# A change to a kernel

A Trainium2 kernel in raw Bass. Each change is traced through the code before it is run; then its result is given, and at the end why.

## The inputs

From the reference program:

~~~python
D_MODEL = 1024
BATCH = 1
SEQ = 256
DEPTH = 1
GRID_W = 64
CTX_LEN = 256
N_MIXERS = 2
CONV_WIDTH = 3
GLA_HEADS = 4
GLA_DK_TOT = D_MODEL // 2
GLA_DV_TOT = D_MODEL
GLA_DK = GLA_DK_TOT // GLA_HEADS
GLA_DV = GLA_DV_TOT // GLA_HEADS
GLA_GATE_RANK = 16
GLA_TAU = 16.0
GLA_CHUNK = 64
D_FF = -(-8 * D_MODEL // (3 * 256)) * 256
N_ADA = 6
EPS = 1e-6
DEPTH_2 = 2
D_FF_2 = 2816
N_NORMS = 6
HEAD_DIM = 64
CONV_CH = 512
CONV_K = 31
SWA_HQ = 8
SWA_HKV = 2
SWA_G = SWA_HQ // SWA_HKV
WINDOW = 128
BLK = 128
FOX_H = 16
AB_IN = 2 * CONV_CH + SWA_HQ * HEAD_DIM + 2 * SWA_HKV * HEAD_DIM
AB_OUT = CONV_CH + SWA_HQ * HEAD_DIM
FOX_IN = 3 * FOX_H * HEAD_DIM + FOX_H
FOX_OUT = FOX_H * HEAD_DIM
NEG = -1e30
_drawn_inputs = setup_inputs
def setup_inputs(seed=0):
    out = dict(first_inputs(seed))
    for name, value in second_inputs(seed + 1).items():
        if name != "x":
            out[name + "_2"] = value
    return out
def setup_inputs(seed=0):
    import zlib
    import numpy as np
    out = dict(_drawn_inputs(seed))
    spreads = {}
    factors = {'norm1_g': 3.016, 'norm2_g': 6.493, 'conv_ln_b_2': 2.976}
    for name, (base, spread) in spreads.items():
        noise = np.random.default_rng([zlib.crc32(name.encode()), seed]).standard_normal(out[name].shape)
        drawn = base * np.exp(spread * noise) if base else spread * noise
        out[name] = __import__('jax').numpy.asarray(drawn.astype(out[name].dtype))
    for name, factor in factors.items():
        out[name] = (out[name] * factor).astype(out[name].dtype)
    return out
~~~

## The kernel

This version passes the check below. Parts that the changes do not touch are left out, as marked.

~~~python
from contextlib import ExitStack
import concourse.bass as bass
from concourse import mybir
ALU = mybir.AluOpType
ACT = mybir.ActivationFunctionType
F32 = mybir.dt.float32
F32R = mybir.dt.float32r
AX_X = mybir.AxisListType.X
P = 128
SEQ = 256
TOKT = SEQ // P
D = 1024
KT = D // P
EPS = 1e-6
NEG = -1e30
SLOT = 2048
NSLOT = 3
# ... lines 18 to 32 left out
CONV, FFN0, FFN1, AB, FFN2, FFN3, FOX, FFN4 = range(8)
UNITS = {CONV: 16, AB: 11, FOX: 16}
BASE = {}
_n = 0
for _s in range(8):
    BASE[_s] = _n
    _n += UNITS.get(_s, FFN_UNITS)
TOTAL = _n
C_CONVW, C_CB, C_LNG, C_LNB, C_PRE = 0, 24, 28, 32, 36
# ... lines 42 to 46 left out
HALF = D // 2
QUARTER = D // 4
# ... lines 49 to 53 left out
NORMED = (CONV, FFN0, AB, FOX)
FOLDED = (FFN1, FFN2, FFN3, FFN4)
# ... lines 56 to 58 left out
def xn_count(s, t):
    return 2 * NORMED.index(s) + t + 1
# ... lines 61 to 63 left out
STAT_Y = 18
# ... lines 65 to 67 left out
LATE = [BASE[s] + 1 for s in range(FFN0, FFN4 + 1)]
def gain_column(n):
    for i, s in enumerate(FOLDED):
        o = n - BASE[s]
# ... lines 72 to 75 left out
def block_program(nc, out, **w):
# ... lines 77 to 85 left out
    def ffn_weights(s):
# ... lines 87 to 90 left out
        layer, half = {FFN1: (0, 0), FFN2: (0, 1), FFN3: (1, 0), FFN4: (1, 1)}[s]
# ... lines 92 to 94 left out
    def norm_row(layer, i):
        return w["norm_g_2"][layer, i:i + 1, :].to_broadcast([P, D])
    PRE_ROW = {FFN1: (0, 0), AB: (0, 2), FFN2: (0, 4), FFN3: (1, 0), FOX: (1, 2), FFN4: (1, 4)}
    POST_ROW = {FFN1: (0, 1), AB: (0, 3), FFN2: (0, 5), FFN3: (1, 1), FOX: (1, 3), FFN4: (1, 5)}
    with ExitStack() as ctx:
        def sb(name, shape, dt=F32):
            return ctx.enter_context(nc.sbuf_tensor(name, shape, dt))
        def sem(name):
            return ctx.enter_context(nc.semaphore(name))
        ps = ctx.enter_context(nc.psum_tensor("ps", [P, 8, 512], F32))
        raw = sb("raw", [P, NSLOT, SLOT])
        w_hi = sb("w_hi", [P, NSLOT, SLOT], F32R)
        w_lo = sb("w_lo", [P, NSLOT, SLOT], F32R)
        x = sb("x_sb", [P, TOKT, D])
        tmp = sb("tmp", [P, TOKT, D])
        xn = sb("xn", [P, TOKT, D])
        xT_hi = sb("xT_hi", [P, KT, SEQ], F32R)
        xT_lo = sb("xT_lo", [P, KT, SEQ], F32R)
        yT_hi = sb("yT_hi", [P, KT, SEQ], F32R)
        yT_lo = sb("yT_lo", [P, KT, SEQ], F32R)
        act_pair = sb("act_pair", [P, 2 * TOKT, FCH])
        sil = act_pair[:, 0:TOKT, :]
        hid = act_pair[:, TOKT:2 * TOKT, :]
        hT_hi = sb("hT_hi", [P, 2, SEQ], F32R)
        hT_lo = sb("hT_lo", [P, 2, SEQ], F32R)
        rows = sb("rows", [P, 4, D])
        ident = sb("ident", [P, P])
        ones = sb("ones", [P, P])
        upper = sb("upper", [P, P])
        par_rows = sb("par_rows", [P, 2, P])
        par = sb("par", [P, N_PAR])
        cw31 = sb("cw31", [P, P])
        mask32 = sb("mask32", [P, 32])
        cond = sb("cond", [P, KT])
        eps = sb("eps", [P, 1])
# ... lines 130 to 135 stand in the diff
        zf_raw = sb("zf_raw", [P, KT, FOX_H])
        cT = sb("cT", [P, SEQ])
        arena = sb("arena", [P, 11776])
        def part(at, *shape):
            n = 1
            for k in shape:
                n *= k
            assert at + n <= 11776
# ... lines 144 to 149 left out
        rows_flat = rows[:, :, :].rearrange("p r d -> p (r d)")
        quarter_raw = [[part(4096 * q + 2048 * a, 4, 2, QUARTER) for a in range(2)] for q in range(2)]
        quarter_raw.append([rows_flat[:, 2048 * a:2048 * a + 2048].rearrange("p (k s c) -> p k s c", k=4, s=2) for a in range(2)])
        quarter_raw.append([b[:, :, :].rearrange("p t (u s c) -> p (t u) s c", u=2, s=2) for b in (tmp, xn)])
        ada_v_raw = part(0, 2, 2, D)
        ada_p_raw = [part(4096, 2, D), xn[:, :, :]]
        ada_acc = part(6144, D)
        mod_raw = [ada_v_raw[:, 0, :, :], ada_v_raw[:, 1, :, :], rows[:, 2:4, :], tmp[:, :, :]]
        half_sum = act_pair[:, 0:TOKT, :].rearrange("p t c -> p (t c)")
        scale2_sum = act_pair[:, TOKT:2 * TOKT, :].rearrange("p t c -> p (t c)")
        cond_rows = part(11296, P)[0:KT, :]
        cond32 = part(11424, KT, 32)
        sel = part(11680, 3)
        gate_c = part(7168, CCT, SEQ)
        u_pad = part(8192, CCT, SEQ // GRID_W, GRID_W + 2)
        conv_acc = part(9248, CCT, SEQ)
        conv_y = part(10272, CCT, SEQ)
        xnT = part(9248, KT, SEQ)
        alibi = part(0, SWA_HQ, 384)
        rep = part(3072, 4, CCT, REP_W)
        sig = part(7616, TOKT, CONV_CH)
        acc31 = part(7616, CCT, SEQ)
        p_ab = part(8640, 2, 2, 384)
        pT_ab = part(10176, 2, 2, 384)
        ln_y = part(8640, TOKT, CONV_CH)
        ab_y = part(10176, CCT, SEQ)
        ab_rows = rows[:, 2:4, :].rearrange("p a d -> p (a d)")
# ... lines 177 to 181 left out
        tap_w = [b[:, :, :].rearrange("p t d -> p (t d)").rearrange("p (m g c) -> p m g c", m=TAPM // 2, g=CG)
                 for b in (xn, tmp)]
        q_fox = part(0, KT, SEQ)
        k_fox = part(2048, KT, SEQ)
        decay = part(4096, FOX_H, 384)
        zf_hi, zf_lo = [v[:, 4:8, :].rearrange("p k c -> p (k c)").rearrange("p (k c) -> p k c", k=KT) for v in (yT_hi, yT_lo)]
        zf_4 = part(7168, 4, SEQ)
        pT_fox = part(10240, 2, 2, 384)
        v_fox = tmp
        p_fox = xn[:, :, :].rearrange("p t d -> p (t d)")[:, 0:1536].rearrange(
            "p (b h s) -> p b h s", b=2, h=2)
        q_of = {AB: q_ab, FOX: q_fox}
        p_of = {AB: p_ab, FOX: p_fox}
        pT_of = {AB: pT_ab, FOX: pT_fox}
        landed = [sem(f"landed{i}") for i in range(NSLOT)]
        hi_ready = sem("hi_ready")
        hi_piece = sem("hi_piece")
        raw_done = sem("raw_done")
        w_used = sem("w_used")
        x_landed = [sem(f"x_landed{i}") for i in range(TOKT)]
        par_landed = sem("par_landed")
        quarter_landed = [[sem(f"quarter_landed{q}{a}") for a in range(2)] for q in range(4)]
        part_landed = [sem(f"part_landed{i}") for i in range(NSLOT)]
        part_hi = sem("part_hi")
        part_lo = sem("part_lo")
        xnT_first = sem("xnT_first")
        rest_landed = sem("rest_landed")
        half_ps = sem("half_ps")
# ... lines 210 to 228 left out
        ada_p_landed = [sem(f"ada_p_landed{i}") for i in range(2)]
        ada_p_bias = sem("ada_p_bias")
        ada_p_done = sem("ada_p_done")
        ada_ps = sem("ada_ps")
        ada_row_a = sem("ada_row_a")
        ada_row_v = sem("ada_row_v")
        tap_cleared = sem("tap_cleared")
        g2_row_landed = sem("g2_row_landed")
# ... lines 237 to 242 stand in the diff
        x_rstd = sem("x_rstd")
        x_mid = sem("x_mid")
        gained = sem("gained")
        gain_sq = sem("gain_sq")
        both_sq = sem("both_sq")
        gain_ok = sem("gain_ok")
        t_done = sem("t_done")
        x_new = sem("x_new")
# ... lines 251 to 309 left out
        def slot_of(n):
            return n % NSLOT
        def weight_count(n):
            return n + 1
# ... lines 314 to 317 left out
        def y_unit(b):
            return BASE[b] + UNITS.get(b, FFN_UNITS) - 1
        first_item = {AB: 0, FOX: 4}
        out_kt = {AB: 4, FOX: 0}
# ... lines 322 to 329 left out
        def ffn_index(s):
            return (FFN0, FFN1, FFN2, FFN3, FFN4).index(s)
        block = ctx.enter_context(nc.Block())
        @block.sync
        def _(sp):
            def load(n, j, dst_src):
# ... lines 336 to 338 left out
                for dst, src in dst_src:
                    sp.dma_start(dst, src).then_inc(landed[slot_of(n)], 16)
            def columns(n, wd, k0, c0, width, kts=4):
                dst = raw[:, slot_of(n), 0:kts * width].rearrange("p (k c) -> p k c", k=kts)
                h = kts // 2
                return [(dst[:, i:i + h, :], wd[:, k0 + i:k0 + i + h, c0:c0 + width]) for i in (0, h)]
            def pair_rows(n, wd, k):
                dst = raw[:, slot_of(n), :].rearrange("p (k c) -> p k c", k=2)
                return [(dst[:, i:i + 1, :], wd[:, bass.ds(k + i, 1), :]) for i in range(2)]
            def up_unit(n, gate, up, k0, c0):
                dst = raw[:, slot_of(n), :].rearrange("p (k h c) -> p k h c", k=4, h=2)
                return [(dst[:, :, i, :], wd[:, k0:k0 + 4, bass.ds(c0, FCH)]) for i, wd in enumerate((gate, up))]
            def load_rows(s):
# ... lines 352 to 354 left out
                post = w["final_g"].rearrange("(a d) -> a d", a=1).to_broadcast([P, D]) if s == FFN0 \
                    else norm_row(*POST_ROW[s])
                sp.dma_start(rows[:, 1, :], post).then_inc(rows_landed, 16)
                if s + 1 in NORMED:
                    sp.dma_start(rows[:, 0, :], norm_row(*PRE_ROW[s + 1])).then_inc(rows_landed, 16)
# ... lines 360 to 377 left out
            def load_mod(q):
# ... lines 379 to 383 left out
                sp.dma_start(mod_raw[q % 4], ada_w[:, k:k + 2, section * D:(section + 1) * D]).then_inc(mod_landed[q % 4], 16)
# ... lines 385 to 392 left out
            def load_part(i, a):
# ... lines 394 to 397 left out
                sp.dma_start(dst, src).then_inc((landed if a else part_landed)[slot_of(n + i)], 16)
# ... lines 399 to 422 left out
            sp.dma_start(rows[:, 0, :], w["norm2_g"].to_broadcast([P, D])).then_inc(g2_row_landed, 16)
# ... lines 424 to 435 left out
            sp.dma_start(zf_raw[:, :, :], fox_in[:, :, 3 * D:3 * D + FOX_H]).then_inc(misc_landed, 16)
# ... lines 437 to 484 left out
        def _(pe):
# ... lines 486 to 525 left out
            def first_units(s, banks):
# ... lines 527 to 537 left out
                fresh_lo(s, n, 0, 1, banks[1]).then_inc(w_used, 1)
            def second_unit(s, bank):
                fresh_hi(s, BASE[s] + 1, 1, 1, bank)
                fresh_lo(s, BASE[s] + 1, 1, 1, bank).then_inc(w_used, 1)
# ... lines 542 to 561 left out
            def ffn(s):
# ... lines 563 to 567 left out
                def chunk(n_a, j_hid, j, first):
# ... lines 569 to 571 left out
                    up_part(n_a, 0, 1, j).then_inc(w_used, 1)
                    turn_hid(s, j_hid)
                    up_part(n_a + 1, 4, 0, j).then_inc(up_tok0, 1)
                    up_part(n_a + 1, 4, 1, j).then_inc(w_used, 1)
                    pe.wait_ge(hT_ok, NCH * f + j_hid + 1)
                    down_part(n_a + 2, hT_hi, hT_lo, 0, 0, first, False, j)
                    down_part(n_a + 2, hT_hi, hT_lo, 0, 1, first, False, j).then_inc(w_used, 1)
# ... lines 579 to 588 left out
                up_part(last - 3, 0, 1).then_inc(w_used, 1)
                turn_hid(s, NCH - 2)
                up_part(last - 2, 4, 0).then_inc(up_tok0, 1)
                up_part(last - 2, 4, 1).then_inc(w_used, 1)
# ... lines 593 to 601 left out
                down_part(last, yT_hi, yT_lo, 0, 0, False, True).then_inc(y_tok0, 1)
                down_part(last - 1, hT_hi, hT_lo, 0, 1, False, False).then_inc(w_used, 1)
# ... lines 604 to 606 left out
                down_part(last, yT_hi, yT_lo, 0, 1, False, True, ks=(1,)).then_inc(w_used, 1)
                if s + 1 in NORMED:
                    keep_warm(WARM_NORMED)
            def channel_ks(i, bank, u, hi, lo, k):
# ... lines 611 to 615 left out
                if k == 3:
                    mm.then_inc(w_used, 1)
# ... lines 618 to 621 left out
            def channel_part(i, k):
# ... lines 623 to 625 left out
                if k == 3:
                    pe.wait_ge(raw_done, weight_count(i))
# ... lines 628 to 667 left out
            def pair_part(n, h, bank):
# ... lines 669 to 674 left out
                if h == 1:
                    mm.then_inc(w_used, 1)
# ... lines 677 to 774 left out
            for i, tk in ((0, 0), (0, 1), (1, 0), (1, 1), (2, 0), (3, 0), (2, 1), (3, 1)):
                pe.wait_ge(yT_ok, i // 2 + 1)
                mm = down_part(n + 12 + i, yT_hi, yT_lo, 2 * i, tk, i == 0, i == 3)
                if tk:
                    mm.then_inc(w_used, 1)
                elif i == 3:
                    mm.then_inc(y_tok0, 1)
# ... lines 782 to 795 left out
            token_part(n + 2, 0, 7, 1).then_inc(w_used, 1)
# ... lines 797 to 802 left out
            token_part(n + 3, 1, 7, 1).then_inc(w_used, 1)
# ... lines 804 to 811 left out
            mm.then_inc(w_used, 1)
# ... lines 813 to 868 left out
            down_part(n + 7, yT_hi, yT_lo, 4, 1, True, False).then_inc(w_used, 1)
            down_part(n + 8, yT_hi, yT_lo, 6, 1, False, False).then_inc(w_used, 1)
            pe.wait_ge(yT_ok, 3)
            down_part(n + 9, yT_hi, yT_lo, 0, 0, False, False)
            down_part(n + 10, yT_hi, yT_lo, 2, 0, False, True).then_inc(y_tok0, 1)
            down_part(n + 9, yT_hi, yT_lo, 0, 1, False, False).then_inc(w_used, 1)
            down_part(n + 10, yT_hi, yT_lo, 2, 1, False, True, ks=(0,))
            turn_x(FFN2, 0)
            down_part(n + 10, yT_hi, yT_lo, 2, 1, False, True, ks=(1,)).then_inc(w_used, 1)
            ffn(FFN2)
            ffn(FFN3)
            n = BASE[FOX]
            def value_part(u, t):
                mm = token_part(n + u, u % 2, 4 + 2 * (u // 2) + t, t)
                if t == 1:
                    mm.then_inc(w_used, 1)
# ... lines 885 to 888 left out
            def distance_rows(quad):
# ... lines 890 to 892 left out
                for i in (2 * quad, 2 * quad + 1):
                    for g in range(2):
                        h = 2 * i + g
                        r = slice(32 * (h % 4), 32 * (h % 4) + FOX_H)
# ... lines 897 to 899 left out
            first_units(FOX, (4, 5))
            pe.wait_ge(xT_ok, 4 * FOX + 4)
# ... lines 902 to 923 left out
            def out_part(u, t, ks=(0, 1)):
# ... lines 925 to 928 left out
                if t == 1:
                    mm.then_inc(w_used, 1)
                elif u == 15:
                    mm.then_inc(y_tok0, 1)
# ... lines 933 to 938 left out
            for i in range(FOX_H // 2):
                if i:
                    turn_probs(FOX, i - 1)
                pe.wait_ge(evac_a, EVAC_AB + 2 + 2 * (i // 2 + 1))
                scores(FOX, i)
                half(2 * i + 1)
                if i:
                    head_outputs(FOX, i - 1)
                half(2 * i + 2)
            turn_probs(FOX, 7)
            out_part(14, 1, ks=(0,))
            head_outputs(FOX, 7)
# ... lines 951 to 958 left out
        def _(act):
# ... lines 960 to 964 left out
            def split(n, j=0, wait_used=True):
                v = weight_count(n) - 1
                if n >= TOTAL:
                    return
                act.wait_ge(landed[slot_of(n)], landed_count(n) + 32 * j if isinstance(j, int) else j * 32 + landed_count(n))
                if not (isinstance(j, int) and v + NSLOT * j < NSLOT):
                    act.wait_ge(w_used, v - NSLOT + 1 + NSLOT * j)
                g = gain_column(n)
                if g is None:
                    act.activation(w_hi[:, slot_of(n), :], raw[:, slot_of(n), :], ACT.Copy).then_inc(hi_ready, 1)
                else:
                    for k in range(4):
                        c = slice(k * 512, (k + 1) * 512)
                        a = act.activation(w_hi[:, slot_of(n), c], raw[:, slot_of(n), c], ACT.Copy, scale=par[:, g + k:g + k + 1])
                    a.then_inc(hi_ready, 1)
            def quarter(n, k):
                if k == 0:
                    act.wait_ge(landed[slot_of(n)], landed_count(n))
                    act.wait_ge(w_used, weight_count(n) - NSLOT)
                g = gain_column(n)
                c = slice(k * 512, (k + 1) * 512)
                act.activation(w_hi[:, slot_of(n), c], raw[:, slot_of(n), c], ACT.Copy,
                               scale=1.0 if g is None else par[:, g + k:g + k + 1]).then_inc(hi_ready if k == 3 else hi_piece, 1)
            def square_root(c, src, junk, sq, std, count, less=0):
                act.activation(junk, src, ACT.Square, scale=D ** -0.5, accum_out=stat[:, 0, c:c + 1]).then_inc(sq, 1)
                act.wait_ge(sq, count - less)
                act.activation(stat[:, 1, c:c + 1], stat[:, 0, c:c + 1], ACT.Sqrt, bias=eps[:, 0:1]).then_inc(std, 1)
# ... lines 992 to 999 stand in the diff
                for h in range(2):
                    act.wait_ge(xT_ps, 4 * s + 2 * t + h + 1)
                    if s == FFN0:
                        for k in range(4):
                            a = act.activation(xT_hi[:, 4 * h + k, t * P:(t + 1) * P], ps[:, turn_bank(s, t, h), k * P:(k + 1) * P],
                                               ACT.Identity, bias=mod[:, 0, 4 * h + k:4 * h + k + 1])
                    else:
                        a = act.activation(xT_hi[:, 4 * h:4 * h + 4, t * P:(t + 1) * P],
                                           ps[:, turn_bank(s, t, h), :].rearrange("p (k c) -> p k c", k=4), ACT.Copy)
                    a.then_inc(xT_hi_ok, 1)
            def between(b, func=None):
                s = b + 1
                def before(t):
                    act.wait_ge(x_new, x_count(b, t, 1))
                    root_x(x_event(s), t)
# ... lines 1015 to 1017 left out
                def summed_square(t):
                    c = 2 * FINAL_EVENT + t
                    act.wait_ge(x_mid, 2 * t + 2)
                    act.activation(tmp[:, t, :], x[:, t, :], ACT.Square, scale=D ** -0.5,
                                   accum_out=stat[:, 0, c:c + 1]).then_inc(x_sq, 1)
                def gained_square(t):
# ... lines 1024 to 1026 left out
                    act.activation(tmp[:, t, :], xn[:, t, :], ACT.Square, scale=D ** -0.5,
                                   accum_out=stat[:, 0, c:c + 1]).then_inc(gain_sq, 1)
                n = BASE[s] + 1 if s < 8 else None
                if b == CONV:
                    act.wait_ge(ada_row_a, 2)
                    before(0)
                    for k in range(4):
                        quarter(n, k)
                    turned_hi(s, 0)
                    before(1)
                    split(n + 1)
                    turned_hi(s, 1)
                elif s in NORMED:
                    after(0)
                    for k in range(3):
                        quarter(n, k)
                    before(0)
                    after(1)
                    turned_hi(s, 0)
                    quarter(n, 3)
                    before(1)
                    split(n + 1)
                    turned_hi(s, 1)
                elif s in FOLDED:
                    if b > FFN0:
                        after(0)
                    for k in range(2):
                        quarter(n, k)
                    turned_hi(s, 0)
                    for k in (2, 3):
                        quarter(n, k)
                    if b > FFN0:
                        after(1)
                        before(0)
                        split(n + 1)
                        turned_hi(s, 1)
                        before(1)
                    else:
# ... lines 1065 to 1072 left out
                        act.activation(stat[:, 1, f:f + 2], stat[:, 0, f:f + 2], ACT.Sqrt, bias=eps[:, 0:1]).then_inc(x_std, 2)
                        act.wait_ge(both_sq, 1)
                        act.activation(stat[:, 1, c:c + 2], stat[:, 2, c:c + 2], ACT.Sqrt).then_inc(x_std, 2)
# ... lines 1076 to 1078 left out
                if func is not None:
                    warm_up(func)
            def ffn(s):
                f, n = ffn_index(s), BASE[s]
                v = weight_count(n)
                def gates(j):
                    for t in range(TOKT):
                        if t == 0:
                            act.wait_ge(up_tok0, NCH * f + 1 + j)
                        else:
                            act.wait_ge(w_used, v + 1 if isinstance(j, int) and j == 0 else v + 3 * j)
                        c = 2 * x_event(s) + t
                        act.activation(sil[:, t, :], ps[:, t, 0:FCH], ACT.Silu,
                                       scale=stat[:, 2, c:c + 1] if s in FOLDED else 1.0).then_inc(sil_done, 1)
# ... lines 1093 to 1109 left out
                def gate_row(h):
                    act.wait_ge(ada_ps, 4 + h)
                    act.activation(rows[:, 2, h * 512:(h + 1) * 512], ps[:, 3, :], ACT.Copy).then_inc(ada_row_a, 1)
# ... lines 1113 to 1118 left out
                warm_up(ACT.Sqrt)
# ... lines 1120 to 1123 left out
            act.dma_start(par_rows[C_B1:C_B1 + 16, 0, :], w["ada_b"][:, 0:2 * D].rearrange("l (r q) -> (l r) q", q=P)).then_inc(par_landed, 16)
# ... lines 1125 to 1128 left out
            warm_up(ACT.Sqrt)
# ... lines 1130 to 1140 left out
            n = BASE[CONV]
# ... lines 1142 to 1144 left out
            def split_part(i, a):
                act.wait_ge((landed if a else part_landed)[slot_of(i)], 16 * (i // NSLOT + 1))
                if i >= NSLOT and a == 0:
                    act.wait_ge(w_used, weight_count(i) - NSLOT)
                c = slice(1024 * a, 1024 * a + 1024)
                act.activation(w_hi[:, slot_of(i), c], raw[:, slot_of(i), c], ACT.Copy).then_inc(hi_ready if a else part_hi, 1)
            def modulated_hi(b):
                act.wait_ge(mod_ok, b + 1)
                for k in (2 * b, 2 * b + 1):
                    a = act.activation(xT_hi[:, k, :], xnT[:, k, :], ACT.Identity, scale=mod[:, 1, k:k + 1], bias=mod[:, 0, k:k + 1])
# ... lines 1155 to 1177 left out
            def gate_out(h):
                act.wait_ge(w_used, weight_count(n + (7 if h else 3)))
# ... lines 1180 to 1183 left out
            def middle_taps(h):
                act.wait_ge(evac_v, 3 if h else 1)
                for c in range(CCT):
                    wt = C_CONVW + KT + 4 * h + c
                    act.activation(conv_acc[:, c, :].rearrange("p (r c) -> p r c", r=4), u_pad[:, c, :, 1:1 + GRID_W], ACT.Copy,
                                   scale=par[:, wt:wt + 1]).then_inc(tap_first, 1)
# ... lines 1190 to 1210 left out
            act.activation(rows[:, 1, :], ps[:, 0:2, :].rearrange("p b n -> p (b n)"), ACT.Copy).then_inc(ada_row_a, 1)
# ... lines 1212 to 1241 left out
            def conv_out(c):
                act.wait_ge(conv_pe, 2 * (c // 2) + 2)
                act.activation(acc31[:, c, :], ps[:, 6 + c // 2, (c % 2) * SEQ:(c % 2 + 1) * SEQ], ACT.Identity,
                               bias=par[:, C_CB + c:C_CB + c + 1]).then_inc(conv_done, 1)
            def queries_out(u):
                act.wait_ge(w_used, weight_count(n + u))
# ... lines 1248 to 1251 left out
            act.wait_ge(w_used, weight_count(n + 1))
# ... lines 1253 to 1260 left out
            act.wait_ge(w_used, weight_count(n + 4))
# ... lines 1262 to 1288 left out
            warm_up(ACT.Sqrt)
            for t in range(TOKT):
                act.wait_ge(ln_stat, t + 1)
                act.activation(zf[:, 7, 8 * t + 2:8 * t + 3], zf[:, 7, 8 * t + 1:8 * t + 2], ACT.Sqrt, bias=eps[:, 0:1]).then_inc(ln_std, 1)
# ... lines 1293 to 1297 left out
            for c in range(CCT):
                a = act.activation(ab_y[:, c, :], ps[:, 6 + c // 2, (c % 2) * SEQ:(c % 2 + 1) * SEQ], ACT.Silu,
                                   scale=par[:, C_LNG + c:C_LNG + c + 1], bias=par[:, C_LNB + c:C_LNB + c + 1])
# ... lines 1301 to 1303 left out
            warm_up(ACT.Sqrt)
# ... lines 1305 to 1311 left out
            n = BASE[FOX]
            act.wait_ge(zf_p, 1)
            act.activation(zf_4[:, 0, :], ps[:, 0, 0:SEQ], ACT.Identity, bias=par[:, C_BF:C_BF + 1]).then_inc(zf_a, 1)
# ... lines 1315 to 1317 left out
            act.activation(zf_4[:, 2, :], zf_4[:, 2, :], ACT.Ln, bias=1.0).then_inc(zf_e, 1)
            def distances(i):
                act.wait_ge(d_ps, i + 1)
                for g in range(2):
                    h = 2 * i + g
                    src = ps[:, g, 0:SEQ]
                    act.activation(decay[:, h, 0:P], src[:, 0:P], ACT.Identity, bias=zf[:, 6, h:h + 1])
                    a = act.activation(decay[:, h, P:3 * P], src, ACT.Identity, bias=zf[:, 6, 16 + h:17 + h])
                a.then_inc(d_raw_a, 1)
            def values_out(h):
                act.wait_ge(w_used, weight_count(n + 2 * h + 1))
                act.activation(v_fox[:, :, h * 512:(h + 1) * 512], ps[:, 4 + 2 * h:6 + 2 * h, :], ACT.Copy).then_inc(evac_a, 1)
            def heads_out(u):
                act.wait_ge(w_used, weight_count(n + u))
# ... lines 1332 to 1339 left out
            act.activation(zf[:, 6, :], ps[:, 0, SEQ:SEQ + 2 * FOX_H], ACT.Copy, scale=-1.0).then_inc(zf_a, 1)
# ... lines 1341 to 1349 left out
            for i in range(FOX_H // 2):
                if i < 7:
                    heads_out(5 + i)
                if i:
                    probs_out(FOX, i - 1)
                split(n + 8 + i)
                exps(FOX, i)
                if i:
                    outputs_hi(FOX, i - 1)
            warm_up(ACT.Sqrt)
            probs_out(FOX, 7)
            split(n + 16)
            outputs_hi(FOX, 7)
            between(FOX, ACT.Silu)
# ... lines 1364 to 1366 left out
        def _(dve):
# ... lines 1368 to 1372 left out
            def split(n, j=0):
                if n >= TOTAL:
                    return
                dve.wait_ge(hi_ready, weight_count(n) + NSLOT * j)
                g = gain_column(n)
                if g is None:
                    dve.tensor_tensor(w_lo[:, slot_of(n), :], raw[:, slot_of(n), :], w_hi[:, slot_of(n), :].bitcast(F32),
                                      ALU.subtract).then_inc(raw_done, 1)
                else:
                    for k in range(4):
                        c = slice(k * 512, (k + 1) * 512)
                        o = dve.scalar_tensor_tensor(w_lo[:, slot_of(n), c], raw[:, slot_of(n), c], par[:, g + k:g + k + 1],
                                                     w_hi[:, slot_of(n), c].bitcast(F32), ALU.mult, ALU.subtract)
                    o.then_inc(raw_done, 1)
            def split_piece(n, pieces):
                if n >= TOTAL:
                    return
                g = gain_column(n)
                for k in pieces:
                    if k == 3:
                        dve.wait_ge(hi_ready, weight_count(n))
                    else:
                        dve.wait_ge(hi_piece, 3 * LATE.index(n) + k + 1)
                    c = slice(k * 512, (k + 1) * 512)
                    lo, v, hi = w_lo[:, slot_of(n), c], raw[:, slot_of(n), c], w_hi[:, slot_of(n), c].bitcast(F32)
                    if g is None:
                        o = dve.tensor_tensor(lo, v, hi, ALU.subtract)
                    else:
                        o = dve.scalar_tensor_tensor(lo, v, par[:, g + k:g + k + 1], hi, ALU.mult, ALU.subtract)
                    if k == 3:
                        o.then_inc(raw_done, 1)
            def reciprocal_root(c, std, rstd, count):
                dve.wait_ge(std, count)
                dve.reciprocal(stat[:, 2, c:c + 1], stat[:, 1, c:c + 1]).then_inc(rstd, 1)
                dve.wait_ge(rstd, count)
                return stat[:, 2, c:c + 1]
            def rms_x(e, t):
                return reciprocal_root(2 * e + t, x_std, x_rstd, 2 * e + t + 1)
            def output(t):
                return ps[:, 4 + 2 * t:6 + 2 * t, :].rearrange("p b n -> p (b n)")
# ... lines 1413 to 1427 stand in the diff
                    o = dve.scalar_tensor_tensor(x[:, t, c], tmp[:, t, c], scale, x[:, t, c], ALU.mult, ALU.add)
                    o.then_inc(x_mid if b == FFN0 else x_new, 1)
            def joined_roots():
                c, f = 2 * x_event(FFN1), 2 * FINAL_EVENT
                dve.wait_ge(x_sq, f + 2)
                dve.wait_ge(gain_sq, 2)
                link(dve.tensor_scalar(stat[:, 1, c:c + 2], stat[:, 0, f:f + 2], EPS, EPS * EPS, ALU.mult, ALU.add))
                dve.tensor_tensor(stat[:, 2, c:c + 2], stat[:, 1, c:c + 2], stat[:, 0, c:c + 2], ALU.add).then_inc(both_sq, 1)
                dve.wait_ge(x_std, f + 2)
                dve.reciprocal(stat[:, 2, f:f + 2], stat[:, 1, f:f + 2]).then_inc(x_rstd, 2)
                dve.wait_ge(x_std, c + 2)
                dve.reciprocal(stat[:, 2, c:c + 2], stat[:, 1, c:c + 2]).then_inc(x_rstd, 2)
            def final_x(t):
                f = 2 * FINAL_EVENT + t
                for h in range(2):
                    c = slice(h * 512, (h + 1) * 512)
                    dve.tensor_scalar(x[:, t, c], xn[:, t, c], stat[:, 2, f:f + 1], None, ALU.mult).then_inc(x_new, 1)
            def norm_x(s, t):
                r = rms_x(x_event(s), t)
                dve.scalar_tensor_tensor(xn[:, t, :], x[:, t, :], r, rows[:, 0, :], ALU.mult, ALU.mult).then_inc(xn_done, 1)
            def turned_lo(s, t):
                for h in range(2):
                    at = xT_lo[:, 4 * h:4 * h + 4, t * P:(t + 1) * P]
                    dve.wait_ge(xT_hi_ok, 4 * s + 2 * t + h + 1)
                    if s == FFN0:
                        for k in range(4 * h, 4 * h + 4):
                            o = dve.scalar_tensor_tensor(xT_lo[:, k, t * P:(t + 1) * P], ps[:, turn_bank(s, t, h), (k % 4) * P:(k % 4 + 1) * P],
                                                         mod[:, 0, k:k + 1], xT_hi[:, k, t * P:(t + 1) * P].bitcast(F32),
                                                         ALU.add, ALU.subtract)
                        o.then_inc(xT_ok, 1)
                        continue
                    dve.tensor_tensor(at, ps[:, turn_bank(s, t, h), :].rearrange("p (k c) -> p k c", k=4),
                                      xT_hi[:, 4 * h:4 * h + 4, t * P:(t + 1) * P].bitcast(F32), ALU.subtract).then_inc(xT_ok, 1)
            def between(b):
                s = b + 1
                if b > CONV:
                    dve.wait_ge(rows_landed, rows_count(b))
                n = BASE[s] + 1 if s < 8 else None
                residual(b, 0)
                if b == CONV:
                    norm_x(s, 0)
                    residual(b, 1)
                    turned_lo(s, 0)
                    split_piece(n, (0, 1, 2, 3))
                    norm_x(s, 1)
                    turned_lo(s, 1)
                elif s in NORMED:
                    split_piece(n, (0, 1, 2))
                    norm_x(s, 0)
                    residual(b, 1)
                    turned_lo(s, 0)
                    split_piece(n, (3,))
                    norm_x(s, 1)
                    turned_lo(s, 1)
                elif b == FFN0:
                    split_piece(n, (0, 1))
                    turned_lo(s, 0)
                    split_piece(n, (2, 3))
                    residual(b, 1)
                    turned_lo(s, 1)
                    split(n + 1)
                    joined_roots()
                elif s in FOLDED:
                    split_piece(n, (0, 1))
                    turned_lo(s, 0)
                    split_piece(n, (2, 3))
# ... lines 1494 to 1501 left out
            def gate_weights():
# ... lines 1503 to 1505 left out
                dve.tensor_tensor(zf_lo.rearrange("p k (o h) -> p k o h", o=8), zf_8,
                                  zf_hi.bitcast(F32).rearrange("p k (o h) -> p k o h", o=8), ALU.subtract).then_inc(zf_ok, 1)
            def ffn(s):
                f, n = ffn_index(s), BASE[s]
                def hidden(j):
                    for t in range(TOKT):
                        dve.wait_ge(sil_done, 2 * NCH * f + t + 1 + 2 * j)
                        up = ps[:, t, FCH:2 * FCH]
                        if s in FOLDED:
                            c = 2 * x_event(s) + t
                            o = dve.scalar_tensor_tensor(hid[:, t, :], up, stat[:, 2, c:c + 1], sil[:, t, :], ALU.mult, ALU.mult)
                        else:
                            o = dve.tensor_tensor(hid[:, t, :], up, sil[:, t, :], ALU.mult)
                        o.then_inc(hid_done, 1)
                def turned(j, dst, hi):
                    dve.wait_ge(hT_hi_ok, NCH * f + 1 + j)
                    dve.tensor_tensor(dst, ps[:, 2, :].rearrange("p (f c) -> p f c", f=2), hi.bitcast(F32),
                                      ALU.subtract).then_inc(hT_ok, 1)
# ... lines 1524 to 1531 left out
                if s == FFN1:
# ... lines 1533 to 1542 left out
            n = BASE[CONV]
            for t in range(TOKT):
                dve.tensor_scalar(xn[:, t, :], x[:, t, :], rms_x(0, t), None, ALU.mult).then_inc(xn_done, 1)
            def modulation(q):
                dve.wait_ge(mod_ps, q + 1)
                c = slice(2 * q, 2 * q + 2)
                sums = ps[:, 1 if q else 5, 0:4].rearrange("p (s c) -> p s c", s=2)
                dve.tensor_tensor(mod[:, :, c], sums, par[:, C_B1:C_B1 + 16].rearrange("p (s c) -> p s c", s=2)[:, :, c],
                                  ALU.add).then_inc(mod_mid, 1)
                dve.wait_ge(mod_mid, q + 1)
                dve.scalar_tensor_tensor(mod[:, 1, c], mod[:, 1, c], 1.0, par[:, C_G1 + 2 * q:C_G1 + 2 * q + 2],
                                         ALU.add, ALU.mult).then_inc(mod_ok, 1)
                dve.wait_ge(mod_ok, q + 1)
            def modulated_lo(b):
                fresh = soft[:, :, :].rearrange("p a b -> p (a b)").rearrange("p (k c) -> p k c", k=2)
                for i, k in enumerate((2 * b, 2 * b + 1)):
                    o = dve.tensor_scalar(fresh[:, i, :], xnT[:, k, :], mod[:, 1, k:k + 1], mod[:, 0, k:k + 1], ALU.mult, ALU.add)
# ... lines 1560 to 1564 left out
                dve.tensor_tensor(xT_lo[:, 2 * b:2 * b + 2, :], fresh, xT_hi[:, 2 * b:2 * b + 2, :].bitcast(F32),
                                  ALU.subtract).then_inc(xT_ok, 1)
            def split_part(i, a, ks=(0, 1)):
                if a:
                    dve.wait_ge(hi_ready, weight_count(i))
                else:
                    dve.wait_ge(part_hi, weight_count(i))
                for k in ks:
                    c = slice((2 * a + k) * 512, (2 * a + k + 1) * 512)
                    dve.tensor_tensor(w_lo[:, slot_of(i), c], raw[:, slot_of(i), c], w_hi[:, slot_of(i), c].bitcast(F32),
                                      ALU.subtract).then_inc(raw_done if 2 * a + k == 3 else part_lo, 1)
# ... lines 1576 to 1601 left out
            def u_out(h):
                dve.wait_ge(w_used, weight_count(n + (9 if h else 4)))
# ... lines 1604 to 1609 left out
            def outer_taps(h):
                for i, tp in ((0, 0), (1, 2)):
                    for c in range(CCT):
# ... lines 1613 to 1618 left out
                        dve.scalar_tensor_tensor(o, u_pad[:, c, :, tp:tp + GRID_W], par[:, wt:wt + 1], o, ALU.mult, ALU.add).then_inc(tap, 1)
            def conv_out(h):
                dve.wait_ge(w_used, weight_count(n + (11 if h else 5)))
# ... lines 1622 to 1624 left out
                dve.tensor_tensor(conv_y.rearrange("p a b -> p (a b)"), ps[:, 4:6, :].rearrange("p b n -> p (b n)"),
                                  conv_acc.rearrange("p a b -> p (a b)"), ALU.mult).then_inc(evac_v, 1)
            def conv_lo(h):
                dve.wait_ge(yT_hi_ok, h + 1)
                dve.tensor_tensor(yT_lo[:, 4 * h:4 * h + 4, :], conv_y, yT_hi[:, 4 * h:4 * h + 4, :].bitcast(F32),
                                  ALU.subtract).then_inc(yT_ok, 1)
            def section_sum(i, acc):
                dve.wait_ge(sum_bias, 64)
                dve.wait_ge(mod_sum_ps, 4 * i + 4)
                dve.tensor_tensor(acc, ps[:, 0, :], acc, ALU.add).then_inc(mod_sum_sb, 1)
# ... lines 1635 to 1658 left out
            dve.scalar_tensor_tensor(rows[:, 0, :], ps[:, 0:2, :].rearrange("p b n -> p (b n)"), 1.0, rows[:, 0, :],
                                     ALU.add, ALU.mult).then_inc(ada_row_v, 1)
# ... lines 1661 to 1676 left out
            def scaled(s, i, bias, sink=None):
# ... lines 1678 to 1681 left out
                dve.scalar_tensor_tensor(p[:, i % 2, :, :], ps[:, item_bank(i):item_bank(i) + 2, 0:384], DH ** -0.5, bias,
                                         ALU.mult, ALU.add).then_inc(s_sb, 1)
# ... lines 1684 to 1694 left out
                dve.tensor_scalar(soft[:, 1, c:c + 4], soft[:, 0 if sink is None else 4, c:c + 4], -1.0, None,
                                  ALU.mult).then_inc(m_ok, 1)
# ... lines 1697 to 1714 left out
            def outputs_lo(s, i):
                dve.wait_ge(oT_hi_ok, first_item[s] + i + 1)
                dve.tensor_tensor(yT_lo[:, out_kt[s] + i, :], ps[:, item_bank(i), 0:SEQ],
                                  yT_hi[:, out_kt[s] + i, :].bitcast(F32), ALU.subtract).then_inc(oT_ok, 1)
# ... lines 1719 to 1728 left out
            def glu(t):
                dve.tensor_tensor(sig.rearrange("p a b -> p (a b)")[:, t * 512:(t + 1) * 512], ps[:, 6 + t, :],
                                  sig.rearrange("p a b -> p (a b)")[:, t * 512:(t + 1) * 512], ALU.mult).then_inc(evac_v, 1)
# ... lines 1732 to 1737 left out
            dve.wait_ge(w_used, weight_count(n + 3))
# ... lines 1739 to 1770 left out
            for t in range(TOKT):
                dve.tensor_scalar(ln_y[:, t, :], ps[:, 6 + t, :], zf[:, 7, 8 * t:8 * t + 1], zf[:, 7, 8 * t + 3:8 * t + 4],
                                  ALU.subtract, ALU.mult).then_inc(ln_out, 1)
            outputs_lo(AB, 3)
            dve.wait_ge(yT_hi_ok, 3)
            dve.tensor_tensor(yT_lo[:, 0:4, :], ab_y, yT_hi[:, 0:4, :].bitcast(F32), ALU.subtract).then_inc(yT_ok, 1)
# ... lines 1777 to 1785 left out
            dve.scalar_tensor_tensor(zf_4[:, 1, :], zf_4[:, 0, :], -1.0, zf_4[:, 0, :], ALU.mult, ALU.min).then_inc(zf_z, 1)
# ... lines 1787 to 1789 left out
            dve.tensor_tensor_scan(cT[:, :], zf_4[:, 2, :], zf_4[:, 3, :], 0.0, ALU.add, ALU.subtract).then_inc(zf_v, 1)
# ... lines 1791 to 1807 left out
            for i in range(FOX_H // 2):
# ... lines 1809 to 1814 left out
                if i:
                    outputs_lo(FOX, i - 1)
            probs_out(FOX, 7)
            outputs_lo(FOX, 7)
            split(n + 16)
            between(FOX)
# ... lines 1821 to 1823 left out
        def _(pool):
# ... lines 1825 to 1829 left out
            pool.memset(eps[:, :], EPS)
# ... lines 1831 to 1838 left out
            link(pool.tensor_tensor(sel[:, 0:2], ident[:, 0:64:32], ident[:, 64:P:32], ALU.add))
            link(pool.memset(cond32[:, :, :], 0.0))
            pool.tensor_tensor(sel[:, 2:3], sel[:, 0:1], sel[:, 1:2], ALU.add)
# ... lines 1842 to 1854 left out
            def sum_rows(acc, section):
                for h in range(2):
                    pool.dma_start(acc[32 * h:32 * h + 1, :],
                                   w["ada_b"][:, section * D + h * HALF:section * D + (h + 1) * HALF]).then_inc(sum_bias, 16)
# ... lines 1859 to 1865 left out
            def load_ada_p(q):
                c0, k = ADA_P[q // ADA_CH] * D, 2 * (q % ADA_CH)
                pool.dma_start(ada_p_slot(q), ada_w[:, k:k + 2, c0:c0 + D]).then_inc(ada_p_landed[q % 2], 16)
            def ada_p_slot(q):
                return ada_v_raw[:, 1, :, :] if q >= ADA_CH and q % 2 else ada_p_raw[q % 2]
            def ada_p_chunk(q):
                pool.wait_ge(ada_p_landed[q % 2], 16 * (q // 2 + 1))
                for i in range(2):
                    k = 2 * (q % ADA_CH) + i
                    a = ada_p_slot(q)[:, i, :]
                    link(pool.tensor_scalar(a, a, cond[:, k:k + 1], None, ALU.mult))
                    o = pool.tensor_tensor(ada_acc, a, ada_acc, ALU.add)
# ... lines 1878 to 1882 left out
            def ada_p_section(i):
                link(pool.memset(ada_acc, 0.0))
                pool.dma_start(ada_acc[0:1, :], w["ada_b"][:, ADA_P[i] * D:(ADA_P[i] + 1) * D]).then_inc(ada_p_bias, 16)
# ... lines 1886 to 1906 left out
            for t in range(TOKT):
                pool.wait_ge(x_mid, 2 * t + 2)
                pool.tensor_tensor(xn[:, t, :], x[:, t, :], rows[:, 1, :], ALU.mult).then_inc(gained, 1)
            pool.wait_ge(ada_ps, 5)
            pool.wait_ge(x_rstd, 2 * x_event(FFN1) + 2)
# ... lines 1912 to 1918 left out
            for h in range(SWA_HQ):
                slope = 2.0 ** (-8.0 * (h + 1) / SWA_HQ)
                b0, b1 = alibi[:, h, 0:P], alibi[:, h, P:3 * P]
                link(pool.tensor_scalar(alibi[:, h, :], dist, -slope, None, ALU.mult))
                link(pool.affine_select(out=b1, in_=b1, compare_op=ALU.is_ge, fill=NEG, base=P,
                                        pattern=[[-1, 2 * P]], channel_multiplier=1))
                pool.affine_select(out=b0, in_=b0, compare_op=ALU.is_ge, fill=NEG, base=0,
                                   pattern=[[-1, P]], channel_multiplier=1)
                a = pool.affine_select(out=b1, in_=b1, compare_op=ALU.is_ge, fill=NEG, base=-1,
                                       pattern=[[1, 2 * P]], channel_multiplier=-1)
            a.then_inc(bias_built, 1)
            pool.wait_ge(xT_ok, 4 * AB + 4)
            pool.wait_ge(raw_done, weight_count(BASE[AB] + 6))
            cw = cw31[:, :].rearrange("p (m g) -> p m g", m=TAPM)
            for h in range(2):
                o = pool.tensor_tensor(tap_w[h].rearrange("p m g c -> p (m g) c"),
                                       cw[:, 4 * h:4 * h + 4, :].rearrange("p m (g o) -> p (m g) o", o=1).to_broadcast([P, 4 * CG, 32]),
                                       mask32[:, :].rearrange("p (o c) -> p o c", o=1).to_broadcast([P, 4 * CG, 32]), ALU.mult)
            o.then_inc(tap_w_ok, 1)
            for i in range(FOX_H // 2):
                pool.wait_ge(d_raw_v if i % 2 else d_raw_a, i // 2 + 1)
                for h in (2 * i, 2 * i + 1):
                    d = decay[:, h, :].rearrange("p (k s) -> p k s", k=3)[:, 0::2, :]
                    a = pool.affine_select(out=d, in_=d, compare_op=ALU.is_ge, fill=NEG, base=0,
                                           pattern=[[0, 2], [-1, P]], channel_multiplier=1)
                a.then_inc(d_ok, 1)
_INS = ["x", "c", "ada_w", "ada_b", "norm1_g", "norm2_g", "conv_w_in", "conv_w", "conv_w_out", "ffn_w_in", "ffn_w_out",
        "final_g", "norm_g_2", "ffn_w_gate_2", "ffn_w_up_2", "ffn_w_down_2", "ab_w_in_2", "conv_w_2", "conv_b_2",
        "conv_ln_g_2", "conv_ln_b_2", "swa_sinks_2", "ab_w_out_2", "fox_w_in_2", "fox_b_f_2", "fox_w_out_2"]
def kernel(**inputs):
# ... lines 1949 to 1957 left out
    out = nc.dram_tensor("out", (1, SEQ, D), F32, kind="ExternalOutput").ap()
# ... lines 1959 to 1961 left out
~~~

## The check

Each version is built for the chip and then run in the instruction-level simulator with its race detector on. The run must end, and the outputs must be finite and agree with the reference within bounds. A version can fail by a data race, a semaphore race, a deadlock, NaN or inf, wrong values, a read of memory that it has not written, or a refusal by the build. The simulator fills memory that was never written with NaN and refuses most reads of bytes that still belong to an earlier tile.

## Change 1, to the kernel above

~~~diff
--- before.py
+++ after.py
@@ -130,6 +130,7 @@
         warm = sb("warm", [P, 28])
         mod = sb("mod", [P, 2, KT])
         stat = sb("stat", [P, 3, 32])
+        y_part_sq = sb("y_part_sq", [P, 2, 14])
         sinks = sb("sinks", [P, SWA_HQ])
         soft = sb("soft", [P, 8, 64])
         zf = sb("zf", [P, 8, 2 * FOX_H])
@@ -237,6 +238,8 @@
         y_tok0 = sem("y_tok0")
         y_sq = sem("y_sq")
         y_std = sem("y_std")
+        y_part = sem("y_part")
+        y_part_eps = sem("y_part_eps")
         y_rstd = sem("y_rstd")
         x_sq = sem("x_sq")
         x_std = sem("x_std")
@@ -992,8 +995,14 @@
             def root_y(b, t):
                 act.wait_ge(w_used if t else y_tok0, weight_count(y_unit(b)) if t else b + 1)
                 e = 2 * (b - FFN1) + t
-                square_root(STAT_Y + e, ps[:, 4 + 2 * t:6 + 2 * t, :].rearrange("p b n -> p (b n)"), xn[:, t, :],
-                            y_sq, y_std, e + 1)
+                act.activation(xn[:, t, 0:512], ps[:, 4 + 2 * t, :], ACT.Square, scale=D ** -0.5,
+                               accum_out=y_part_sq[:, 0, e:e + 1]).then_inc(y_part, 1)
+                act.activation(xn[:, t, 512:D], ps[:, 5 + 2 * t, :], ACT.Square, scale=D ** -0.5,
+                               accum_out=stat[:, 0, STAT_Y + e:STAT_Y + e + 1]).then_inc(y_sq, 1)
+                act.wait_ge(y_sq, e + 1)
+                act.wait_ge(y_part_eps, e + 1)
+                act.activation(stat[:, 1, STAT_Y + e:STAT_Y + e + 1], stat[:, 0, STAT_Y + e:STAT_Y + e + 1], ACT.Sqrt,
+                               bias=y_part_sq[:, 1, e:e + 1]).then_inc(y_std, 1)
             def root_x(e, t):
                 square_root(2 * e + t, x[:, t, :], (tmp if e else xn)[:, t, :], x_sq, x_std, 2 * e + t + 1, 2 if e > FINAL_EVENT else 0)
             def turned_hi(s, t):
@@ -1413,15 +1422,20 @@
             def residual(b, t):
                 if b == FFN0:
                     dve.wait_ge(ada_row_a, 4)
+                scale = 1.0
                 if b <= FFN0:
                     dve.wait_ge(w_used if t else y_tok0, weight_count(y_unit(b)) if t else b + 1)
                     dve.tensor_tensor(tmp[:, t, :], output(t), rows[:, 2 if b else 1, :], ALU.mult).then_inc(t_done, 1)
-                    scale = 1.0
                 else:
                     e = 2 * (b - FFN1) + t
-                    r = reciprocal_root(STAT_Y + e, y_std, y_rstd, e + 1)
-                    dve.scalar_tensor_tensor(tmp[:, t, :], output(t), r, rows[:, 1, :], ALU.mult, ALU.mult).then_inc(t_done, 1)
-                    scale = 1.0 if b in (AB, FOX) else 0.5
+                    part = 1.0 if b in (AB, FOX) else 0.5
+                    dve.wait_ge(y_part, e + 1)
+                    dve.tensor_scalar(y_part_sq[:, 1, e:e + 1], y_part_sq[:, 0, e:e + 1], EPS, None, ALU.add).then_inc(y_part_eps, 1)
+                    dve.scalar_tensor_tensor(tmp[:, t, 0:512], ps[:, 4 + 2 * t, :], part, rows[:, 1, 0:512], ALU.mult, ALU.mult)
+                    dve.wait_ge(y_sq, e + 1)
+                    dve.scalar_tensor_tensor(tmp[:, t, 512:D], ps[:, 5 + 2 * t, :], part, rows[:, 1, 512:D],
+                                             ALU.mult, ALU.mult).then_inc(t_done, 1)
+                    scale = reciprocal_root(STAT_Y + e, y_std, y_rstd, e + 1)
                 dve.wait_ge(t_done, 2 * b + t + 1)
                 for h in range(2):
                     c = slice(h * 512, (h + 1) * 512)
~~~

### Trace

1. The hunks in order.
 - A new SBUF tensor `y_part_sq` of [P, 2, 14] fp32 is added.
 - Semaphores `y_part` and `y_part_eps` are added.
 - ACT `root_y` becomes two half-row Squares, over banks 4+2t and 5+2t. It then waits on `y_sq` and `y_part_eps` and runs Sqrt with a pointer bias.
 - DVE `residual` for b > FFN0 adds EPS to the first partial sum and multiplies each half by `part` and the gain row. It then obtains the reciprocal root and passes it as `scale` to the update of x.

2. Index ranges. `e = 2 * (b - FFN1) + t` has FFN1 = 2 and FFN4 = 7, so e runs from 0 to 11. The width 14 holds it, and `STAT_Y + e` ends at 29, below 32.

3. Space. Growth is 28 * 4 = 112 bytes per partition, but the kernel is near the limit.
 - The rings take 73728, x/tmp/xn 24576 and xT/yT 32768.
 - `act_pair` takes 4096, since the two FCH halves of a 512-column bank give FCH = 256. `hT` takes 4096 and `rows` 16384.
 - ident, ones and upper take 1536, `par_rows` 1024, `cw31` 512 and `soft` 2048. `zf` takes 1024, `zf_raw` 512, `cT` 1024 and `arena` 47104.
 - These sum to 210432. mask32, cond, eps, warm, mod, stat and sinks add 756, giving 211188.
 - `N_PAR` is left out. If its columns come from the two 128-row blocks of `par_rows`, it is at most 256, or 1024 bytes, giving 212212. With the new 112 the total is 212324, against about 208 KiB = 212992 usable in the Trainium skill's SBUF page. It fits under that bound, with little to spare.

4. Who writes the new bytes? For e = 0, the first Square's `accum_out` writes `y_part_sq[:, 0, 0]` and increments `y_part` to 1. DVE waits for `y_part >= 1`, reads it, writes `y_part_sq[:, 1, 0]` and increments `y_part_eps` to 1. ACT waits for 1 before using it as bias. The last trip, e = 11, uses 12 in each case. Every read has its write and wait.

5. Arithmetic. The first half sum is s1 and the second s2, each scaled by 1/D through `scale=D ** -0.5` before squaring. Sqrt computes sqrt(s2 + (s1 + EPS)), which equals the old sqrt(s + EPS) up to rounding. DVE forms y * part * g, then adds that times r to x. The old form was (y * r * g) * part. `part` keeps the 1.0 and 0.5 cases. For b <= FFN0, `scale = 1.0` is set above the branch. Values agree.

6. Can ACT and DVE meet in one PSUM bank? For t = 0, ACT reads bank 4 and then bank 5. DVE reads bank 4 after `y_part`, so ACT has finished bank 4 and may be in bank 5. DVE touches bank 5 only after `dve.wait_ge(y_sq, e + 1)`. For t = 1 the same holds for banks 6 and 7. The Trainium skill's PSUM page makes the bank and quadrant the unit of collision, and these never coincide.

7. PE against the new reads. ACT's first Square follows `y_tok0` or the last `w_used` of the block, so PE has finished both banks of that token, and DVE inherits this through `y_part`. `t_done` now follows DVE's second read, which follows `y_sq`. Anyone freed by `t_done` or `x_new` still comes after all ACT and DVE reads.

8. Is the earlier write of `tmp[:, t, 0:512]` safe? It used to follow `y_std` and now follows only `y_part`. Other users are ACT's junk in `root_x`, the tap weights in AB and `v_fox`. ACT's junk writes precede the next `root_y` on ACT's in-order queue. PE's reads of `v_fox` and the taps precede its `y_tok0` increment. The removed interval held only ACT's work on xn and stat, so no tmp access loses its ordering.

9. The first tmp product carries no increment. `dve.wait_ge(t_done, 2 * b + t + 1)` follows the second product. VectorE is strict FIFO, and waiting for the later instruction's completion covers the earlier one. `reciprocal_root` waits on `y_rstd` before its value is used as a pointer scalar, so the same-engine hazard on r is closed too. DVE's EPS sum is consumed on ACT behind a semaphore.

10. xn junk. The first half is written before `y_part`, the second before `y_sq`. `y_std` comes after ACT saw both, so later writers such as `norm_x` remain ordered.

11. Does ACT's new wait on DVE close a cycle? ACT's `after(t)` presumably calls `root_y`; its definition is left out. In the NORMED case ACT runs after(0), quarters 0 to 2, before(0), after(1). DVE runs residual 0, pieces 0 to 2, `norm_x(s, 0)`, residual 1. Everything DVE needs before residual 1 is issued on ACT before after(1): `hi_piece` from the quarters and `x_std` from before(0). No cycle forms.

12. In the FOLDED case with b > FFN0, ACT runs after(0), quarters 0 and 1, turned_hi 0, quarters 2 and 3, after(1), before(0), split. DVE's printed part is residual 0, pieces 0 and 1, turned_lo 0, pieces 2 and 3, all fed by ACT work before after(1). The following DVE lines are left out. A root of token 0 or `split(n + 1)` ahead of residual 1 would hang there, but nothing printed shows that order. The FFN0 branch puts `residual(b, 1)` directly after the pieces.

13. Entry to `between`. After FOX, DVE first runs probs_out, outputs_lo and `split(n + 16)`; probs_out is fed by PE, and the other two by ACT instructions before ACT's `between(FOX)`. At after(0), ACT waits for DVE, which needs only `rows_landed` and `y_part`. PE's `turn_x(FFN2, 0)` before the last token 1 product needs x of token 0, which depends only on e even, so that chain runs forward. The b = FFN4 tail is left out on both engines.

14. Semaphores and legality. `y_part` is raised only by ACT and `y_part_eps` only by DVE, both monotone and in order. The DVE products take one PSUM tensor and one SBUF tensor with an immediate. The new bias is a [P, 1] SBUF operand. All are legal.

15. Weighing. The riskiest new access is DVE reading bank 4+2t while ACT squares bank 5+2t, closed by `y_part` and then `y_sq`. The riskiest new wait is `y_part_eps` on ACT; the printed orders close it, leaving a small hang risk in the unprinted tails. The forecast is a pass.

Verdict before the run: it passes the check (chance of passing: 84 in 100).

### Result

The version passed the check.

## Why change 1 passed

A near version failed with a data race:

~~~text
PsumBankConflict: PSUM bank conflict (core 0): Activation READ(ps) and the earlier DVE READ(ps) both use PSUM bank 4, partitions 0-31, and nothing orders them: the earlier instruction is DVE instruction #344 and engine Activation is only synchronized with DVE instructions through #342.
[cut]
~~~

From that version to this one (the hunks that bear on the fault; 8 others are left out):

~~~diff
--- before.py
+++ after.py
@@ -239,4 +239,6 @@
         y_sq = sem("y_sq")
         y_std = sem("y_std")
+        y_part = sem("y_part")
+        y_part_eps = sem("y_part_eps")
         y_rstd = sem("y_rstd")
         x_sq = sem("x_sq")
@@ -994,6 +996,12 @@
                 act.wait_ge(w_used if t else y_tok0, weight_count(y_unit(b)) if t else b + 1)
                 e = 2 * (b - FFN1) + t
-                square_root(STAT_Y + e, ps[:, 4 + 2 * t:6 + 2 * t, :].rearrange("p b n -> p (b n)"), xn[:, t, :],
-                            y_sq, y_std, e + 1)
+                act.activation(xn[:, t, 0:512], ps[:, 4 + 2 * t, :], ACT.Square, scale=D ** -0.5,
+                               accum_out=y_part_sq[:, 0, e:e + 1]).then_inc(y_part, 1)
+                act.activation(xn[:, t, 512:D], ps[:, 5 + 2 * t, :], ACT.Square, scale=D ** -0.5,
+                               accum_out=stat[:, 0, STAT_Y + e:STAT_Y + e + 1]).then_inc(y_sq, 1)
+                act.wait_ge(y_sq, e + 1)
+                act.wait_ge(y_part_eps, e + 1)
+                act.activation(stat[:, 1, STAT_Y + e:STAT_Y + e + 1], stat[:, 0, STAT_Y + e:STAT_Y + e + 1], ACT.Sqrt,
+                               bias=y_part_sq[:, 1, e:e + 1]).then_inc(y_std, 1)
             def root_x(e, t):
                 square_root(2 * e + t, x[:, t, :], (tmp if e else xn)[:, t, :], x_sq, x_std, 2 * e + t + 1, 2 if e > FINAL_EVENT else 0)
@@ -1418,12 +1423,18 @@
                 if b == FFN0:
                     dve.wait_ge(ada_row_a, 4)
-                dve.wait_ge(w_used if t else y_tok0, weight_count(y_unit(b)) if t else b + 1)
                 scale = 1.0
                 if b <= FFN0:
+                    dve.wait_ge(w_used if t else y_tok0, weight_count(y_unit(b)) if t else b + 1)
                     dve.tensor_tensor(tmp[:, t, :], output(t), rows[:, 2 if b else 1, :], ALU.mult).then_inc(t_done, 1)
                 else:
+                    e = 2 * (b - FFN1) + t
                     part = 1.0 if b in (AB, FOX) else 0.5
-                    dve.scalar_tensor_tensor(tmp[:, t, :], output(t), part, rows[:, 1, :], ALU.mult, ALU.mult).then_inc(t_done, 1)
-                    scale = reciprocal_root(STAT_Y + 2 * (b - FFN1) + t, y_std, y_rstd, 2 * (b - FFN1) + t + 1)
+                    dve.wait_ge(y_part, e + 1)
+                    dve.tensor_scalar(y_part_sq[:, 1, e:e + 1], y_part_sq[:, 0, e:e + 1], EPS, None, ALU.add).then_inc(y_part_eps, 1)
+                    dve.scalar_tensor_tensor(tmp[:, t, 0:512], ps[:, 4 + 2 * t, :], part, rows[:, 1, 0:512], ALU.mult, ALU.mult)
+                    dve.wait_ge(y_sq, e + 1)
+                    dve.scalar_tensor_tensor(tmp[:, t, 512:D], ps[:, 5 + 2 * t, :], part, rows[:, 1, 512:D],
+                                             ALU.mult, ALU.mult).then_inc(t_done, 1)
+                    scale = reciprocal_root(STAT_Y + e, y_std, y_rstd, e + 1)
                 dve.wait_ge(t_done, 2 * b + t + 1)
                 for h in range(2):
~~~

The easiest place to break was PSUM: ACT's Squares and DVE's products read the same output banks, 4+2t and 5+2t. In the near version, DVE's only gate on these banks before `scalar_tensor_tensor(tmp[:, t, :], output(t), ...)` was `w_used if t else y_tok0`, the same PE signal that released ACT's Square. Neither reader waited for the other. The message reports this: Activation READ(ps) and the earlier DVE READ(ps) in bank 4, with Activation synchronized only through DVE #342 while the read is #344. That bank belongs to token 0.

Here each product waits for the Square of its own bank. `dve.wait_ge(y_part, e + 1)` stands before the read of bank 4+2t, and `dve.wait_ge(y_sq, e + 1)` before bank 5+2t. While ACT squares 5+2t, DVE reads only 4+2t.

The deciding rule is in the PSUM page and in the message: two engines may not use one bank and quadrant unordered, reads against reads included.

The added handshake also closes. ACT raises `y_part` before it waits for `y_part_eps`, and DVE adds EPS immediately after `y_part`. Sqrt therefore sees the second half sum plus the first plus EPS, the old value up to rounding. The 0.5 or 1.0 factor moved into the product.

On a chip. No chip run of this version is shown, and a pass in the simulator leaves that open.

The trace in hindsight. Step 6 decided it: it followed both bank pairs and named the two waits that the near version lacks.

Step 8 is incomplete where it says "Other users are ACT's junk in `root_x`, the tap weights in AB and `v_fox`": `summed_square` and `gained_square` also write `tmp[:, t, :]`, and `quarter_raw` and `mod_raw` alias `tmp`. The two squares are earlier work on ACT's in-order queue, so the finding stands.

The space sum recounts to 212324 with `N_PAR` at the assumed 256; the pass settles that it fits. Steps 11 to 13 rested partly on left-out lines, among them `after`, DVE's tail of the folded branch and the b = FFN4 tail; the pass settles the hang doubt for the simulator.

To carry over. When a PSUM read on ACT or DVE is moved earlier so that it overlaps the other engine's read of the same output, check bank by bank that a completion wait separates the two readers; a shared wait on PE orders neither against the other.
